# A change to a kernel

A Trainium2 kernel in raw Bass. Each change is traced through the code before it is run; then its result is given, and at the end why.

## The inputs

From the reference program:

~~~python
D_MODEL = 1024
BATCH = 1
SEQ = 4096
DEPTH = 1
CHUNK = 64
N_MIXERS = 4
HEAD_DIM = 64
W_MIX = D_MODEL
N_HEADS = W_MIX // HEAD_DIM
N_KV_HEADS = 4
KV_W = N_KV_HEADS * HEAD_DIM
SWA_WINDOW = 128
SWA_PREV_CHUNKS = SWA_WINDOW // CHUNK - 1
CHUNK_PREV = 8
REL_CLIP = 128
CONV_WIDTH = 3
N_MEM = 256
MEM_HEADS = 4
MEM_HEAD_DIM = 128
MEM_W = MEM_HEADS * MEM_HEAD_DIM
BRANCH_W = W_MIX + MEM_W
DECAY_LORA = 64
ICLR_LORA = 64
RWKV_HEADS = N_HEADS
RWKV_HEAD_DIM = HEAD_DIM
GN_EPS = 64e-5
NORM_EPS = 1e-6
NEG_INF = -1e30
P_A = 3 * W_MIX
P_B = W_MIX + 2 * KV_W
P_C = 3 * W_MIX
P_D = 3 * W_MIX + DECAY_LORA + ICLR_LORA
P_MIX = (P_A, P_B, P_C, P_D)
kernel_name = 'interleaved_chunk_causal_hybrid_trunk'
_drawn_inputs = setup_inputs
def setup_inputs(seed: int = 0) -> dict:
    key = jax.random.key(seed)
    ks = jax.random.split(key, 26)
    f32 = jnp.float32
    def nrm(k, shape, scale):
        return jax.random.normal(k, shape, f32) * scale
    n_a, n_b, n_c, n_d = _n_of(0), _n_of(1), _n_of(2), _n_of(3)
    extra = BRANCH_W + MEM_W
    return {
        'x': nrm(ks[0], (BATCH, SEQ, D_MODEL), 1.0),
        'mem': nrm(ks[1], (BATCH, N_MEM, D_MODEL), 1.0),
        'pre_norm': 1.0 + nrm(ks[2], (DEPTH, D_MODEL), 0.1),
        'post_norm': 1.0 + nrm(ks[3], (DEPTH, D_MODEL), 0.1),
        'mem_norm': 1.0 + nrm(ks[4], (DEPTH, D_MODEL), 0.1),
        'w_mem_kv': nrm(ks[5], (DEPTH, D_MODEL, 2 * MEM_W), D_MODEL ** -0.5),
        'w_out': nrm(ks[6], (DEPTH, BRANCH_W, D_MODEL), BRANCH_W ** -0.5),
        'w_in_a': nrm(ks[7], (n_a, D_MODEL, P_A + extra), D_MODEL ** -0.5),
        'conv_a': nrm(ks[8], (n_a, CONV_WIDTH, W_MIX), CONV_WIDTH ** -0.5),
        'w_in_b': nrm(ks[9], (n_b, D_MODEL, P_B + extra), D_MODEL ** -0.5),
        'sinks_b': nrm(ks[10], (n_b, N_HEADS), 1.0),
        'w_in_c': nrm(ks[11], (n_c, D_MODEL, P_C + extra), D_MODEL ** -0.5),
        'relbias_c': nrm(ks[12], (n_c, N_HEADS, 2 * REL_CLIP + 1), 0.5),
        'w_in_d': nrm(ks[13], (n_d, D_MODEL, P_D + extra), D_MODEL ** -0.5),
        'mu_d': jax.random.uniform(ks[14], (n_d, P_D), f32, 0.0, 1.0),
        'w0_d': jax.random.uniform(ks[15], (n_d, W_MIX), f32, -2.0, 4.0),
        'w2_d': nrm(ks[16], (n_d, DECAY_LORA, W_MIX), DECAY_LORA ** -0.5),
        'a0_d': nrm(ks[17], (n_d, W_MIX), 0.5),
        'a2_d': nrm(ks[18], (n_d, ICLR_LORA, W_MIX), ICLR_LORA ** -0.5),
        'kk_d': 0.85 + nrm(ks[19], (n_d, W_MIX), 0.1),
        'ka_d': 1.0 + nrm(ks[20], (n_d, W_MIX), 0.1),
        'rk_d': nrm(ks[21], (n_d, W_MIX), 0.1),
        'lnw_d': 1.0 + nrm(ks[22], (n_d, W_MIX), 0.1),
        'lnb_d': nrm(ks[23], (n_d, W_MIX), 0.02),
    }
def setup_inputs(seed=0):
    import zlib
    import numpy as np
    out = dict(_drawn_inputs(seed))
    spreads = {}
    factors = {'mem_norm': 7.083}
    for name, (base, spread) in spreads.items():
        noise = np.random.default_rng([zlib.crc32(name.encode()), seed]).standard_normal(out[name].shape)
        drawn = base * np.exp(spread * noise) if base else spread * noise
        out[name] = __import__('jax').numpy.asarray(drawn.astype(out[name].dtype))
    for name, factor in factors.items():
        out[name] = (out[name] * factor).astype(out[name].dtype)
    return out
~~~

## The kernel

This version passes the check below. Parts that the changes do not touch are left out, as marked.

~~~python
from contextlib import ExitStack
import concourse.bass as bass
from concourse import mybir
P = 128
D = 1024
SEQ = 4096
T = 512
NT = SEQ // T
SUB = T // P
KT = D // P
HK = KT // 2
CONV = 3
HALO = CONV - 1
MH = 4
HD = 128
NM = 256
# ... lines 17 to 19 left out
HALF = 512
EPS = 1e-6
SCALE = HD ** -0.5
MACROS = NT // 2
PAIRS = 20
PRODUCTS = 7
ALL_PAIRS = MACROS * PAIRS
STEPS = PAIRS * PRODUCTS
DIRECT = 2
UNITS0 = (PAIRS - DIRECT) * PRODUCTS
KINDS = ["m", "m"] + ["c", "u", "b", "g"] * 4 + ["q", "q"]
FIRST_C, FIRST_Q = 2, 18
LAST_ROWS = list(range(18, PAIRS)) + list(range(18))
# ... lines 33 to 39 stand in the diff
UNIT = 2 * HALF
X_AFTER = {2: 0, 3: 2, 4: 1, 5: 3}
OUT = MACROS
OUT_PAIRS = NT * SUB // 2
LAST_PAIR = ALL_PAIRS + OUT_PAIRS - 1
OUT_STEPS = [(ALL_PAIRS + j, r) for j in range(OUT_PAIRS) for r in range(PRODUCTS)]
HB = MH // 2
# ... lines 47 to 51 left out
SUMS_MACRO = MACROS - 2
# ... lines 53 to 55 left out
MW_AT = [15 + 3 * n + 3 * (n // PRODUCTS) for n in range(HB * PRODUCTS)]
# ... lines 57 to 85 left out
X11, X21, X22, X12 = range(4)
OUT_BLOCKS = (X21, X11, X12, X22)
FIRST_UNITS = [(p, x) for x in (X11, X21, X12, X22) for p in range(DIRECT)]
# ... lines 89 to 109 left out
def built_pair(p):
    if p < PAIRS:
        return p - DIRECT
    return PAIRS - DIRECT + (LATE.index(p) if p in LATE else DIRECT + p - ALL_PAIRS)
def pair_before(p):
    return LATE[-1] if p == ALL_PAIRS else PAIRS - 1 if p == LATE[0] else p - 1
def seven_to(p):
# ... lines 117 to 123 stand in the diff
    ACT = mybir.ActivationFunctionType
    AX = mybir.AxisListType
    with ExitStack() as ctx:
        base = -(-nc.sbuf_base // 64) * 64
        KB = 1024
        def at(name, offset, shape, dt=f32):
            return nc.alloc_sbuf_tensor_at(name, [P] + list(shape), dt, offset=base + offset)
        def sem(name):
            return ctx.enter_context(nc.semaphore(name))
# ... lines 133 to 136 left out
        X_AT = 140 * KB
        x_in = at("x_in", X_AT, [2, KT, T])
# ... lines 139 to 143 left out
        s1 = at("s1", U_AT, [T])
        p5 = at("p5", U_AT + 2 * KB, [T])
        u2 = at("u2", U_AT + 4 * KB, [T])
        st = at("st", U_AT + 6 * KB, [T])
# ... lines 148 to 154 stand in the diff
        ones = at("ones", C_AT, [P])
        ident = at("ident", C_AT + 512, [P])
        conv_w = at("conv_w", C_AT + 1024, [KT, CONV])
        z_halo = at("z_halo", C_AT + 1152, [KT, HALO])
        gains = at("gains", C_AT + 1216, [2, KT])
# ... lines 160 to 164 left out
        ysq = at("ysq", C_AT + 1440, [2, 2])
        yms = at("yms", C_AT + 1472, [2])
        ysd = at("ysd", C_AT + 1504, [2])
        yrs = at("yrs", C_AT + 1536, [2])
# ... lines 169 to 174 stand in the diff
        raw_kv = [raws[:, 0:2, :], raws[:, 2:4, :]]
        out_sums = raws[:, 0:4, :]
        k_hi = at("k_hi", X_AT, [MH, NM], f32r)
        k_lo = at("k_lo", X_AT + 4 * KB, [MH, NM], f32r)
# ... lines 179 to 196 left out
        x_res = [at(f"x_res{n}", X_AT + (8 + 4 * n) * KB, [D]) for n in range(2)]
        XP = len(x_res)
        junk = at("junk", S_AT, [2, HALF])
        psum = ctx.enter_context(nc.psum_tensor("banks", [P, 8, HALF], f32))
# ... lines 201 to 206 stand in the diff
        scores = psum[:, 4:6, :].rearrange("p a (b m) -> p (a b) m", b=2)
# ... lines 208 to 213 left out
        sums_kept = nc.dram_tensor("sums_kept", [4, P, HK, HALF], f32, kind="Internal").ap()
        mw_kept = nc.dram_tensor("mw_kept", [PRODUCTS, HB, P, 2, HALF], f32, kind="Internal").ap()
        g_kept = nc.dram_tensor("g_kept", [NT * SUB, 2, P, HK + HB, P], f32, kind="Internal").ap()
        consts_set = sem("consts_set")
# ... lines 218 to 224 stand in the diff
        q_kept_dma = sem("q_kept_dma")
        m_kept_dma = sem("m_kept_dma")
        g_kept_dma = sem("g_kept_dma")
        mem_dma = sem("mem_dma")
# ... lines 229 to 237 left out
        first_unit_lo = sem("first_unit_lo")
# ... lines 239 to 249 stand in the diff
        spread_done = sem("spread_done")
        normed = sem("normed")
# ... lines 252 to 311 left out
        Y11, Y12 = x_in[:, 0, 0:HK, :], x_in[:, 1, 0:HK, :]
        Y21, Y22 = x_in[:, 0, HK:, :], x_in[:, 1, HK:, :]
        Y_OF = [Y11, Y12, Y12, Y22, Y11, Y21, Y21]
        STAGE = [x_in[:, 0, 0:HK, :], x_in[:, 0, HK:, :]]
# ... lines 316 to 323 stand in the diff
            n = PLACE[p, x]
            if p >= ALL_PAIRS:
                return out_raws[:, x, :]
            return raws[:, n, :] if n < CHUNKS else sqt[:, n - CHUNKS, :]
        def raw_landed(eng, p, x):
            eng.wait_ge(raw_dma[PLACE[p, x]], 16 * TIMES[p, x])
        def raw_used(eng, p, x):
            if p < DIRECT:
                eng.wait_ge(first_unit_lo, FIRST_UNITS.index((p, x)) + 1)
            elif p >= ALL_PAIRS:
                eng.wait_ge(w_lo, BUILT[UNIT_OF[p, {X21: R3, X11: R7, X12: R2, X22: R4}[x]]] + 1)
            elif x in (X11, X21):
                eng.wait_ge(w_sum, sums_before(p, R7))
            else:
                eng.wait_ge(w_lo, BUILT[UNIT_OF[p, {X12: R2, X22: R4}[x]]] + 1)
        def mix_free(eng, p, tile):
            if p == ALL_PAIRS:
                eng.wait_ge(g_kept_dma, 32 * 4 * MACROS)
# ... lines 342 to 363 left out
        OF = {R3: 1, R7: 3, R2: 0, R4: 2}
# ... lines 365 to 373 left out
        def sums_before(p, r):
            if p >= ALL_PAIRS:
                return 4 * built_pair(p) + (R5, R6, R7, R3).index(r) + 1
# ... lines 377 to 384 stand in the diff
                if row_of(p) > FIRST_Q:
                    eng.wait_ge(q_kept_dma, 16 * (2 * m + 1))
                elif m < MACROS - 1:
# ... lines 388 to 397 left out
                eng.wait_ge(m_kept_dma, 16 * 2)
# ... lines 399 to 405 stand in the diff
                if (p, x) in WAS:
                    raw_used(sp, *WAS[p, x])
                if p < ALL_PAIRS:
                    src = w_in[row_of(p), x]
                else:
                    sub = 2 * (p - ALL_PAIRS) + (x in (X21, X22))
                    for h in range(2):
                        sp.wait_ge(mem_kept_dma[h], 16 * MH // 2 * (sub // SUB + 1))
                    sp.wait_ge(g_kept_dma, 32 * 4 * (sub // (2 * SUB) + 1))
                    src = flat(g_kept[sub, 1 * (x in (X22, X12))])
                sp.dma_start(raw(p, x), src).then_inc(raw_dma[PLACE[p, x]], 16)
            def load_x(n, m):
                tile, half = n % 2, n // 2
                sp.dma_start(x_in[:, tile, half * HK:(half + 1) * HK, :],
                             x_t[2 * m + tile][:, half * HK:(half + 1) * HK, :]).then_inc(x_dma[n], 16)
            def load_out(r):
                src = {R1: w_conv[0, :, 0:HK, :], R2: w_conv[0, :, HK:, :], R3: w_conv[1, :, HK:, :],
                       R7: sums_kept[0], R4: sums_kept[1], R5: sums_kept[2], R6: sums_kept[3]}[r]
                sp.dma_start(OUT_OF[r], src).then_inc(stage_dma[r % 2], 16)
# ... lines 425 to 442 left out
            def keep_unit(p, r):
                u = UNIT_OF[p, r]
                slot = u % SLOTS
# ... lines 446 to 464 stand in the diff
                keep_unit(p, r)
                if r == R1 and p < PAIRS - 1:
                    load_raw(p + 1, X11)
# ... lines 468 to 474 left out
            def load_kv(b):
                if b >= 2:
                    sp.wait_ge(w_lo, BUILT[KV_UNIT[b - 2, 1]] + 1)
                sp.dma_start(flat(raw_kv[b % 2]), w_kv[b]).then_inc(kv_dma[b % 2], 16)
# ... lines 479 to 565 left out
            sp.wait_ge(gated, 4 * 4 * MACROS)
# ... lines 567 to 585 left out
            for half in range(2):
                part = slice(half * HALF, (half + 1) * HALF)
                sp.wait_ge(y_final, n + half + 1)
                sp.dma_start(out[n * P:(n + 1) * P, part], x_res[n % XP][:, part]).then_inc(out_last, 16)
            sp.wait_ge(out_last, 32)
        @block.gpsimd
        def _(pool):
            pool.dma_start(gains[:], in_gains).then_inc(small_dma, 16)
            pool.dma_start(conv_w[:], conv).then_inc(small_dma, 16)
            pool.memset(ones[:], 1.0).then_inc(consts_set, 1)
            pool.memset(eps[:], EPS).then_inc(consts_set, 1)
            pool.memset(z_halo[:], 0.0).then_inc(consts_set, 1)
            pool.memset(ident[:], 0.0).then_inc(consts_set, 1)
# ... lines 599 to 604 stand in the diff
                m, i, kind = p // PAIRS, row_of(p), kind_of(p)
# ... lines 606 to 625 left out
            def out_sums_in(k):
# ... lines 627 to 630 left out
                for tile in range(2):
                    pool.dma_start(out_sums[:, 2 * tile:2 * tile + 2, :], w_conv[tile, :, k:KT:HK, :]).then_inc(out_raw_dma, 16)
# ... lines 633 to 635 left out
            def memory_rows_in(k):
                if k:
                    pool.wait_ge(mw_lo, PRODUCTS * k)
                else:
                    pool.wait_ge(w_lo, BUILT[UNIT_OF[LATE[-1], R4]] + 1)
                for tile in range(2):
                    pool.dma_start(out_sums[:, 2 * tile:2 * tile + 2, :], w_mem[tile, :, k:MH:HB, :]).then_inc(mw_raw_dma, 16)
            def memory_rows_out(n):
                pool.wait_ge(mw_lo, n + 1)
# ... lines 645 to 658 stand in the diff
                    if k:
                        out_sums_out(k - 1)
                    if k < HK:
# ... lines 662 to 667 stand in the diff
                    if step == WEIGH_AT[n] + 1:
# ... lines 669 to 675 left out
            pool.dma_start(post_gain[:], post_g).then_inc(post_dma, 16)
# ... lines 677 to 679 left out
            for n in range(NT * SUB - 1):
                pool.wait_ge(y_final, n + 1)
                pool.dma_start(out[n * P:(n + 1) * P, :], x_res[n % XP][:]).then_inc(out_dma[n % XP], 16)
                if n + 2 < NT * SUB:
                    load_residual(n + 2)
            for n in range(XP):
# ... lines 686 to 713 stand in the diff
                if n == 0:
# ... lines 715 to 723 left out
                nc.scalar.activation(dst, src, ACT.Copy).then_inc(w_hi, 1)
# ... lines 725 to 742 left out
            def operand_hi(m, r):
# ... lines 744 to 749 left out
                elif r == R1:
                    act.wait_ge(normed, normed_for(m, "11"))
# ... lines 752 to 755 left out
                elif r == R3:
                    act.wait_ge(normed, normed_for(m, "22"))
                elif r == R2:
                    act.wait_ge(normed, normed_for(m, "21"))
# ... lines 760 to 764 left out
            def evacuate(p, r):
# ... lines 766 to 798 left out
                if kind in "mg" and r in (R3, R7, R2, R4):
# ... lines 800 to 803 left out
                    if r == R4:
                        if kind == "g" and conv_group(p):
                            act.wait_ge(gated, 4 * conv_group(p))
                        dst, src = (st[:] if kind == "g" else mix[:, OF[r], :]), a
                    else:
                        act.wait_ge({R3: c12_done, R7: c22_done, R2: c11_done}[r], seven_to(p))
                        src = temp(p, r)
# ... lines 811 to 818 left out
            def memory_rows_hi(n):
# ... lines 820 to 828 left out
                src = out_sums[:, (0, 3, 1, 2, 3, 0, 1)[i], :]
                nc.scalar.activation(mw_split[n % 2][:, 0, :], src, ACT.Copy).then_inc(mw_hi, 1)
# ... lines 831 to 837 left out
            def soften(n):
# ... lines 839 to 841 left out
                for s in range(SUB):
                    nc.scalar.activation(probs[:, n % 2, s, :], scores[:, s, :], ACT.Exp, scale=SCALE, bias=nmax[:, s:s + 1],
                                         accum_out=rsum[:, s:s + 1]).then_inc(exp_done, 1)
# ... lines 845 to 850 left out
            def attention(step):
# ... lines 852 to 856 left out
                for n in range(HEADS):
                    if step == SCORE_AT[n] + 1:
                        if n + 1 < HEADS:
# ... lines 860 to 875 stand in the diff
                if step + 1 in KV_AT:
                    for half in range(2):
                        kv_hi(KV_AT.index(step + 1), half)
# ... lines 879 to 882 left out
            def first_outputs(n):
                p, f, t, bank = first_output(n)
                act.wait_ge(first_done, (5 if n < 4 else 9) + n)
                dst = mix[:, 2 * f + t, :] if p == 0 else zb[:, 2 * f + t, HALO:]
# ... lines 887 to 907 stand in the diff
# ... lines 908 to 923 left out
            for p in range(DIRECT, ALL_PAIRS):
                m, i = divmod(p, PAIRS)
                for r in range(PRODUCTS):
                    step = i * PRODUCTS + r
# ... lines 928 to 934 stand in the diff
# ... lines 935 to 939 left out
                    if m == SUMS_MACRO and step in MW_AT:
                        memory_rows_hi(MW_AT.index(step))
                    if m and step == R1:
                        operand_hi(m, R2)
# ... lines 944 to 954 stand in the diff
            def norm_root(n):
# ... lines 956 to 966 left out
                nc.scalar.activation(flat(junk), flat(mix[:, n % 2 * 2:n % 2 * 2 + 2, :]), ACT.Square,
                                     accum_out=ysq[:, n % 2, 0:1]).then_inc(ysq_done, 1)
# ... lines 969 to 984 left out
            act.wait_ge(ysd_done, NT * SUB - 2)
            nc.scalar.activation(junk[:, 0, :], mix[:, 3, :], ACT.Square, accum_out=ysq[:, 1, 0:1]).then_inc(ysq_done, 1)
            act.wait_ge(unit_done, ALL_UNITS)
            nc.scalar.activation(junk[:, 1, :], bank_a[LAST_PAIR % 2], ACT.Square,
                                 accum_out=ysq[:, 1, 1:2]).then_inc(ysq_done, 1)
            act.wait_ge(ysq_done, NT * SUB + 1)
            act.wait_ge(bias_done, 1)
            act.wait_ge(yrs_done, NT * SUB - 2)
# ... lines 993 to 1017 stand in the diff
                    dve.wait_ge(normed, normed_for(m, "12"))
                    dst, a, b = Y12, Y12, Y11
                elif n == 1:
                    dve.wait_ge(normed, normed_for(m, "22"))
# ... lines 1022 to 1048 left out
            def memory_rows_lo(n):
                src = out_sums[:, (0, 3, 1, 2, 3, 0, 1)[n % PRODUCTS], :]
# ... lines 1051 to 1130 left out
            def add(p, r):
# ... lines 1132 to 1136 left out
                elif r == R7:
                    dve.wait_ge(p5_done, seven_to(p))
                    src, done = bank_a[p % 2], c22_done
                else:
                    dve.wait_ge(s1_done, seven_to(p))
                    src, done = bank_b, c11_done
# ... lines 1143 to 1152 left out
            def use(p, r):
                kind, n, group = kind_of(p), OF[r], conv_group(p)
                if r != R4:
                    src = temp(p, r)
                elif kind == "g":
                    src = st[:]
                else:
                    dve.wait_ge(unit_done, UNIT_OF[p, R4] + 1)
                    src = bank_a[p % 2]
# ... lines 1162 to 1166 left out
                if kind == "u":
                    dst, done = zb[:, n, HALO:], z_done
                    if r == R4:
                        dve.wait_ge(copied, count("qcy", p))
                else:
                    dst, done = mix[:, n, :], (b_used if kind == "b" else gated)
# ... lines 1173 to 1175 left out
            def convolve(p, n):
# ... lines 1177 to 1204 left out
                nc.vector.scalar_tensor_tensor(out=dst, in0=z[:, 0:T], scalar=w[:, 0:1], in1=dst,
                                               op0=ALU.mult, op1=ALU.add).then_inc(tap0_done, 1)
# ... lines 1207 to 1209 left out
            def row_maxima(n):
                dve.wait_ge(scores_done, n + 1)
                if n:
                    dve.wait_ge(exp_done, n * SUB)
# ... lines 1214 to 1216 left out
            def soften(n):
                dve.wait_ge(exp_done, (n + 1) * SUB)
                nc.vector.reciprocal(rinv[:], rsum[:]).then_inc(rinv_done, 1)
                dve.wait_ge(rinv_done, n + 1)
                for s in range(SUB):
                    row = probs[:, n % 2, s, :]
                    nc.vector.tensor_scalar(row, row, rinv[:, s:s + 1], None, ALU.mult).then_inc(probs_done, 1)
# ... lines 1224 to 1234 left out
            def attention(step):
# ... lines 1236 to 1247 left out
                for n in range(HEADS):
# ... lines 1249 to 1268 stand in the diff
                    nc.vector.tensor_tensor(mem_lo[:], mem_in[:], mem_hi[:].bitcast(f32),
                                            ALU.subtract).then_inc(mem_lo_done, 1)
                if step + 1 in KV_AT:
                    for half in range(2):
# ... lines 1273 to 1315 stand in the diff
            nc.vector.tensor_tensor(hop_lo[:, R6, :, :], Y12, hop_hi[:, R6, :, :].bitcast(f32),
# ... lines 1317 to 1330 left out
            for p in range(DIRECT, ALL_PAIRS):
                m, i = divmod(p, PAIRS)
                kind = kind_of(p)
                for r in range(PRODUCTS):
                    step = i * PRODUCTS + r
# ... lines 1336 to 1342 stand in the diff
                        add(p, r)
# ... lines 1344 to 1374 left out
                        token_sum(m, 3)
# ... lines 1376 to 1386 stand in the diff
                        if step == 99:
                            token_sum(m + 1, 0)
                    if m + 1 == MACROS:
                        memory(p, r, step)
            def finish(n):
                one = slice(n % 2, n % 2 + 1)
                y, row = flat(mix[:, n % 2 * 2:n % 2 * 2 + 2, :]), x_res[n % XP][:]
# ... lines 1394 to 1402 left out
                nc.vector.tensor_tensor(row, y, row, ALU.add).then_inc(y_final, 1)
# ... lines 1404 to 1418 left out
            n, row = NT * SUB - 1, x_res[(NT * SUB - 1) % XP]
            dve.wait_ge(c22_done, seven_to(LAST_PAIR))
            dve.wait_ge(ysq_done, n + 1)
            nc.vector.tensor_scalar(y_bias[:], ysq[:, 1, 0:1], 1.0 / D, EPS, ALU.mult, ALU.add).then_inc(bias_done, 1)
# ... lines 1423 to 1429 left out
            for half in range(2):
                part = row[:, half * HALF:(half + 1) * HALF]
                dve.wait_ge(y_gained, 2)
                nc.vector.scalar_tensor_tensor(out=part, in0=mix[:, 2 + half, :], scalar=yrs[:, 1:2], in1=part,
                                               op0=ALU.mult, op1=ALU.add).then_inc(y_final, 1)
        @block.tensor
        def _(pe):
            def product(dst, left, right, first, last):
                (a, b), (c, d) = left, right
# ... lines 1439 to 1460 stand in the diff
                    return out_slots[n % OUT_SLOTS][:, 0, :], out_slots[n % OUT_SLOTS][:, 1, :]
# ... lines 1462 to 1477 left out
            def memory_rows(p, r, k):
                if r in STREAMED:
                    pe.wait_ge(mw_stream_dma[k], 16 * (STREAM.index((p - ALL_PAIRS, r)) + 1))
                    rows = mw_stream
                else:
                    if p == ALL_PAIRS and k == 0:
                        pe.wait_ge(mw_rows_dma[r], 16)
                    rows = mw_kept_rows[r]
# ... lines 1486 to 1539 left out
            def score(n):
                h = n % MH
                pe.wait_ge(q_lo_done, n + 1)
                if n:
                    pe.wait_ge(exp_done, n * SUB)
# ... lines 1545 to 1550 left out
            def turn(n):
                pe.wait_ge(probs_done, (n + 1) * SUB)
# ... lines 1553 to 1565 left out
            def multiply_first(n):
# ... lines 1567 to 1569 left out
                if n < len(FIRST_UNITS):
                    pe.wait_ge(first_unit_lo, n + 1)
# ... lines 1572 to 1581 left out
            def warm(n):
                for _ in range(n):
# ... lines 1584 to 1596 stand in the diff
            for n in range(4, len(FIRST)):
                multiply_first(n)
            for p in range(DIRECT, ALL_PAIRS):
                m, i = divmod(p, PAIRS)
# ... lines 1601 to 1617 stand in the diff
                            if step == TURN_AT[n]:
# ... lines 1619 to 1626 left out
def kernel(**inputs):
# ... lines 1628 to 1630 left out
    w_in = np.asarray(inputs["w_in_a"])[0]
    w_out = np.asarray(inputs["w_out"])[0]
    w_kv = np.asarray(inputs["w_mem_kv"])[0]
# ... lines 1634 to 1643 left out
    ins = {
# ... lines 1645 to 1650 stand in the diff
        "w_in": np.stack([pair(c) for c in cols]),
        "w_kv": np.stack([columns(w_kv, b * P).reshape(P, 2 * HALF) for b in range(MH)]
                         + list(w_kv[:, MH * HD:].reshape(MH, 2, P, HALF).transpose(0, 2, 1, 3).reshape(MH, P, 2 * HALF))),
# ... lines 1654 to 1665 left out
~~~

## The check

Each version is built for the chip and then run in the instruction-level simulator with its race detector on. The run must end, and the outputs must be finite and agree with the reference within bounds. A version can fail by a data race, a semaphore race, a deadlock, NaN or inf, wrong values, a read of memory that it has not written, or a refusal by the build. The simulator fills memory that was never written with NaN and refuses most reads of bytes that still belong to an earlier tile. The race detector takes semaphore waits and drains, with what follows from them, as order. Queue order serves between TensorE's matmuls and transposes, except in the row-tile case below; on another engine it does not order a compute instruction's write after an earlier compute instruction's read, whatever the distance. It also counts as data races, when nothing orders them, two engines on one PSUM bank and 32-partition quadrant, reads included; two matmuls from different row tiles of one tiling mode into one bank and quadrant; and two Pool instructions in which different Q7 cores both read or both write the same 16 partitions, the cores being counted from each operand's start partition. A wait on an engine's compute instruction covers its earlier compute instructions. Most reads of SBUF or PSUM bytes last written under another tensor's name are refused, padding included.

## Change 1, to the kernel above

~~~diff
--- before.py
+++ after.py
@@ -33,7 +33,7 @@
 SECOND_ROWS = list(range(DIRECT, 18)) + list(range(DIRECT)) + list(range(18, PAIRS))
 LATE = [PAIRS + SECOND_ROWS.index(n) for n in range(DIRECT)]
 LATE_RAW_AT = 96
-WARM = (32, 5, 12)
+WARM = (40, 12)
 R1, R5, R6, R3, R7, R2, R4, M0 = range(PRODUCTS + 1)
 SLOTS = 4
 CHUNKS = 6
@@ -117,7 +117,7 @@
     return p + 1 - DIRECT
 def hop_count(m, r):
     return (R2, M0, R3, R5, R6, R7, R4).index(r) + 1 if m == 0 else m * PRODUCTS + r + 1
-def trunk(nc, x, x_t, mem, in_gains, post_g, conv, w_in, w_kv, w_conv, w_mem, out):
+def trunk(nc, x, x_t, mem, mem_x, in_gains, post_g, conv, w_in, w_kv, w_conv, w_mem, out):
     f32 = mybir.dt.float32
     f32r = mybir.dt.float32r
     ALU = mybir.AluOpType
@@ -148,7 +148,9 @@
         Q_AT = U_AT + 8 * KB
         sqt = at("sqt", Q_AT, [2, T])
         acc = at("acc", Q_AT + 4 * KB, [T])
-        first_sq = at("first_sq", 56 * KB, [2, KT, T])
+        first_rows = at("first_rows", 56 * KB, [2, SUB, D])
+        row = at("row", Q_AT, [D])
+        rs_wide = at("rs_wide", Q_AT + 4 * KB, [T])
         S_AT = Q_AT + 6 * KB
         st_w = at("st_w", S_AT, [2, HALF])
         C_AT = S_AT + 4 * KB
@@ -169,6 +171,7 @@
         tok_sd = at("tok_sd", C_AT + 1568, [2, SUB])
         tok_rs = at("tok_rs", C_AT + 1600, [2, SUB])
         y_bias = at("y_bias", C_AT + 1632, [1])
+        tok_sq = at("tok_sq", C_AT + 1664, [2, SUB])
         mem_in = at("mem_in", X_AT, [KT, NM])
         mem_hi = at("mem_hi", X_AT + 8 * KB, [KT, NM], f32r)
         mem_lo = at("mem_lo", X_AT + 16 * KB, [KT, NM], f32r)
@@ -201,6 +204,7 @@
         bank_a = [psum[:, 0, :], psum[:, 1, :]]
         bank_x = psum[:, 2, :]
         bank_b = psum[:, 3, :]
+        rs_kept = nc.dram_tensor("rs_kept", [NT + 1, T], f32, kind="Internal").ap()
         spread_rs = [psum[:, 4, :], psum[:, 5, :]]
         kv_out = psum[:, 5, 0:NM]
         v_out = psum[:, 6:8, :]
@@ -218,7 +222,6 @@
         small_dma = sem("small_dma")
         post_dma = sem("post_dma")
         x_dma = [sem(f"x_dma{n}") for n in range(4)]
-        first_x_dma = [sem(f"first_x_dma{n}") for n in range(2)]
         raw_dma = [sem(f"raw_dma{n}") for n in range(CHUNKS + 2 + 4)]
         slot_dma = [sem(f"slot_dma{n}") for n in range(SLOTS)]
         slot_kept = [sem(f"slot_kept{n}") for n in range(SLOTS)]
@@ -239,11 +242,11 @@
         first_hop_hi = sem("first_hop_hi")
         first_hop_lo = sem("first_hop_lo")
         first_done = sem("first_done")
-        first_sq_done = sem("first_sq_done")
-        first_added = sem("first_added")
-        sq_done = sem("sq_done")
-        acc_done = sem("acc_done")
-        sums_done = sem("sums_done")
+        first_row_dma = [[sem(f"first_row_dma{t}{c}") for c in range(SUB)] for t in range(2)]
+        row_dma = sem("row_dma")
+        squared = sem("squared")
+        rs_out_dma = sem("rs_out_dma")
+        rs_wide_dma = sem("rs_wide_dma")
         sd_done = sem("sd_done")
         rs_done = sem("rs_done")
         diag_done = sem("diag_done")
@@ -316,8 +319,6 @@
         OUT_OF = [STAGE[n % 2] for n in range(PRODUCTS)]
         def flat(ap):
             return ap.rearrange("p a b -> p (a b)")
-        def sums_of(tile):
-            return first_sq[:, tile, 0, :] if tile < 2 else acc[:]
         def diag_of(tile):
             return st if tile == 1 else acc
         def raw(p, x):
@@ -377,8 +378,6 @@
             return 4 * built_pair(p) + min(r, 4)
         def conv_group(p):
             return (p // PAIRS) * 4 + (row_of(p) - FIRST_C) // 4
-        def added_before(tile):
-            return (tile - 2) * (KT - 1)
         def zb_free(eng, p):
             m = p // PAIRS
             if kind_of(p) == "q":
@@ -399,7 +398,13 @@
         def normed_for(m, block):
             return 2 * KT * m + ("11", "21", "12", "22").index(block) * HK + HK
         def prefetch_steps(m):
-            return (41, 51, 63), (69, 79, 91)
+            return (41, 52, 63), (69, 80, 91)
+        def rows_of(tile, c):
+            if tile < 2:
+                return x[tile * T + c * P:tile * T + (c + 1) * P, :]
+            if tile == NT:
+                return mem_x.rearrange("(p c) d -> p c d", c=NM // P)[:, c, :]
+            return x[tile * T:(tile + 1) * T, :].rearrange("(p c) d -> p c d", c=SUB)[:, c, :]
         @block.sync
         def _(sp):
             def load_raw(p, x):
@@ -446,19 +451,23 @@
                 sp.wait_ge(w_lo, BUILT[u] + 1)
                 sp.dma_start(w_split[row_of(p) * PRODUCTS + r],
                              flat(slots[:, slot, :, :].bitcast(f32))).then_inc(slot_kept[slot], 16)
-            for half in range(2):
-                for part, done in enumerate((first_x_dma[half], x_dma[2 * half])):
-                    two = slice(HK * half + 2 * part, HK * half + 2 * part + 2)
-                    sp.dma_start(x_in[:, 0, two, :], x_t[0][:, two, :]).then_inc(done, 16)
+            def load_first_rows(tile):
+                for c in range(SUB):
+                    sp.dma_start(first_rows[:, tile, c, :], rows_of(tile, c)).then_inc(first_row_dma[tile][c], 16)
+            load_first_rows(0)
+            load_x(0, 0)
             for p in range(DIRECT):
                 load_raw(p, X11)
+            load_x(2, 0)
+            for p in range(DIRECT):
+                load_raw(p, X21)
+            load_first_rows(1)
+            for p in range(DIRECT):
+                load_raw(p, X12)
             load_x(1, 0)
             for p in range(DIRECT):
-                load_raw(p, X21)
+                load_raw(p, X22)
             load_x(3, 0)
-            for x in (X12, X22):
-                for p in range(DIRECT):
-                    load_raw(p, x)
             for x in (X11, X21, X22, X12):
                 load_raw(DIRECT, x)
             for p, r in ORDER[:UNITS0]:
@@ -599,6 +608,29 @@
             pool.wait_ge(consts_set, 4)
             pool.affine_select(out=ident[:], in_=ident[:], compare_op=ALU.not_equal, fill=1.0, base=0,
                                pattern=[[-1, P]], channel_multiplier=1).then_inc(consts_set, 1)
+            def load_row(tile, c):
+                if tile == 2 and c == 0:
+                    pool.wait_ge(first_unit_lo, len(FIRST_UNITS))
+                pool.wait_ge(squared, SUB * tile + c)
+                pool.dma_start(row[:], rows_of(tile, c)).then_inc(row_dma, 16)
+            def spread_wide(tile, n=T):
+                pool.wait_ge(rs_done, tile + 1)
+                pool.dma_start(rs_kept[tile, 0:n].rearrange("(p c) -> p c", p=P), tok_rs[:, tile % 2, 0:n // P]).then_inc(rs_out_dma, 16)
+                pool.wait_ge(rs_out_dma, 16 * (tile - 1))
+                pool.wait_ge(normed, KT * tile)
+                pool.dma_start(rs_wide[:, 0:n], rs_kept[tile, 0:n].partition_broadcast(P)).then_inc(rs_wide_dma, 16)
+            def rows(m, step):
+                for half, (squares, roots, norms) in enumerate(prefetch_steps(m)):
+                    tile = 2 * (m + 1) + half
+                    if step == squares - 11:
+                        load_row(tile, 0)
+                    for c in range(1, SUB):
+                        if step == squares + 3 * c - 2:
+                            load_row(tile, c)
+                    if step == roots + 2:
+                        spread_wide(tile)
+                if m == MACROS - 2 and step == 100:
+                    load_row(NT, 0)
             def kept_as(kept, m, f):
                 return kept[m, 2 * f:2 * f + 2].rearrange("f t p n -> p (f t) n")
             def keep(p):
@@ -645,14 +677,14 @@
                 pool.dma_start(mw_kept[MW_ORDER[n % PRODUCTS], n // PRODUCTS], mw_split[n % 2][:].bitcast(f32)).then_inc(mw_kept_dma[n % 2], 16)
             for p in range((MACROS - 1) * PAIRS):
                 m, i = divmod(p, PAIRS)
-                if m == SUMS_MACRO:
-                    if i == 0:
-                        memory_rows_in(0)
-                    for n, step in enumerate(MW_AT):
-                        if step // PRODUCTS == i:
-                            memory_rows_out(n)
-                            if n == PRODUCTS - 1:
-                                memory_rows_in(1)
+                if m == SUMS_MACRO and i == 0:
+                    memory_rows_in(0)
+                for step in range(PRODUCTS * i, PRODUCTS * (i + 1)):
+                    if m == SUMS_MACRO and step in MW_AT:
+                        memory_rows_out(MW_AT.index(step))
+                        if MW_AT.index(step) == PRODUCTS - 1:
+                            memory_rows_in(1)
+                    rows(m, step)
                 keep(p)
                 if m == SUMS_MACRO and i in SUMS_AFTER:
                     k = SUMS_AFTER.index(i)
@@ -662,6 +694,10 @@
                         out_sums_in(k)
             for step in range(PAIRS * PRODUCTS):
                 p, r = divmod(step, PRODUCTS)
+                if step == 2:
+                    load_row(NT, 1)
+                if step == 7:
+                    spread_wide(NT, NM)
                 if r == R5 and p:
                     keep((MACROS - 1) * PAIRS + p - 1)
                 for n in range(HEADS):
@@ -686,28 +722,20 @@
                 pool.wait_ge(out_dma[n], 16 * len(range(n, NT * SUB - 1, XP)))
         @block.scalar
         def _(act):
-            def first_squares(tile, k):
-                if tile == 0 and k % HK == 0:
-                    act.wait_ge(first_x_dma[k // HK], 16)
-                else:
-                    act.wait_ge(x_dma[tile + 2 * (k // HK)], 16)
-                nc.scalar.activation(first_sq[:, tile, k:k + 2, :], x_in[:, tile, k:k + 2, :],
-                                     ACT.Square).then_inc(first_sq_done, 1)
-            def square(tile, k):
-                src = x_in[:, tile % 2, k, :]
-                act.wait_ge(x_dma[tile % 2 + 2 * (k // HK)], 16 * (tile // 2 + 1))
-                if k == 0:
-                    act.wait_ge(spread_done, tile)
-                    nc.scalar.activation(acc[:], src, ACT.Square).then_inc(sq_done, 1)
-                else:
-                    if added_before(tile) + k > 2:
-                        act.wait_ge(acc_done, added_before(tile) + k - 2)
-                    nc.scalar.activation(sqt[:, k % 2, :], src, ACT.Square).then_inc(sq_done, 1)
+            def square(tile, c):
+                if tile < 2:
+                    src = first_rows[:, tile, c, :]
+                    act.wait_ge(first_row_dma[tile][c], 16)
+                else:
+                    src = row[:]
+                    act.wait_ge(row_dma, 16 * (SUB * (tile - 2) + c + 1))
+                    act.wait_ge(sd_done, tile - 1)
+                nc.scalar.activation(src, src, ACT.Square, accum_out=tok_sq[:, tile % 2, c:c + 1]).then_inc(squared, 1)
             def root(tile, n=T):
-                act.wait_ge(sums_done, tile + 1)
+                act.wait_ge(squared, SUB * tile + n // P)
                 if tile >= 2:
                     act.wait_ge(rs_done, tile - 1)
-                nc.scalar.activation(tok_sd[:, tile % 2, 0:n // P], spread_rs[tile % 2][:, 0:n // P], ACT.Sqrt,
+                nc.scalar.activation(tok_sd[:, tile % 2, 0:n // P], tok_sq[:, tile % 2, 0:n // P], ACT.Sqrt,
                                      scale=1.0 / D, bias=eps[:]).then_inc(sd_done, 1)
             def build_hi(u, src):
                 slot, n = u % SLOTS, u - FIRST_OUT
@@ -860,16 +888,8 @@
                             query(n + 1)
                         soften(n)
             def memory(p, r, step):
-                if 6 <= step < 6 + KT // 2:
-                    for k in (2 * (step - 6), 2 * (step - 6) + 1):
-                        act.wait_ge(mem_dma, 16)
-                        if k == 0:
-                            act.wait_ge(spread_done, NT)
-                            nc.scalar.activation(acc[:, 0:NM], mem_in[:, k, :], ACT.Square).then_inc(sq_done, 1)
-                        else:
-                            if k > 2 or added_before(NT):
-                                act.wait_ge(acc_done, added_before(NT) + max(k - 2, 0))
-                            nc.scalar.activation(sqt[:, k % 2, 0:NM], mem_in[:, k, :], ACT.Square).then_inc(sq_done, 1)
+                if step in (1, 4):
+                    square(NT, step // 4)
                 if step == 15:
                     act.wait_ge(normed, NT * KT + KT)
                     nc.scalar.activation(mem_hi[:], mem_in[:], ACT.Copy).then_inc(mem_hi_done, 1)
@@ -887,21 +907,19 @@
                 nc.scalar.activation(dst, bank, ACT.Silu).then_inc(silu_done, 1)
             act.wait_ge(consts_set, 5)
             nc.scalar.activation(ysd[:, 0:1], eps[:], ACT.Sqrt)
-            for k in range(0, KT, 2):
-                first_squares(0, k)
+            for c in range(SUB):
+                square(0, c)
+            root(0)
             first_units_hi(X11)
-            for k in range(0, HK, 2):
-                first_squares(1, k)
-            root(0)
-            for k in range(HK, KT, 2):
-                first_squares(1, k)
             for half in range(2):
                 two = slice(2 * half, 2 * half + 2)
                 act.wait_ge(normed, 2 * half + 2)
                 nc.scalar.activation(hop_hi[:, R1, two, :], Y11[:, two, :], ACT.Copy).then_inc(first_hop_hi, 1)
             first_units_hi(X21)
+            for c in range(SUB):
+                square(1, c)
+            root(1)
             first_units_hi(X12)
-            root(1)
             operand_hi(0, R2)
             first_units_hi(X22)
             act.wait_ge(normed, normed_for(0, "12"))
@@ -928,7 +946,7 @@
                     if m + 1 == MACROS:
                         if step - 1 in KV_AT:
                             keys_values(KV_AT.index(step - 1))
-                        if step == 12:
+                        if step == 5:
                             root(NT, NM)
                         attention(step)
                     evacuate(p, r)
@@ -944,11 +962,11 @@
                     if m and step == R6:
                         operand_hi(m, R4)
                     if m + 1 < MACROS:
-                        for half, (squares, sums, norms) in enumerate(prefetch_steps(m)):
+                        for half, (squares, roots, norms) in enumerate(prefetch_steps(m)):
                             tile = 2 * (m + 1) + half
-                            if 0 <= step - squares < KT:
-                                square(tile, step - squares)
-                            if step == sums + 1:
+                            if step in range(squares, squares + 3 * SUB, 3):
+                                square(tile, (step - squares) // 3)
+                            if step == roots:
                                 root(tile)
                     else:
                         memory(p, r, step)
@@ -993,25 +1011,26 @@
             nc.scalar.activation(ysd[:, 1:2], ysq[:, 1, 1:2], ACT.Sqrt, scale=1.0 / D, bias=y_bias[:]).then_inc(ysd_done, 1)
         @block.vector
         def _(dve):
-            def add_square(tile, k, n=T):
-                dve.wait_ge(sq_done, (tile - 2) * KT + k + 1)
-                if k > 1:
-                    dve.wait_ge(acc_done, added_before(tile) + k - 1)
-                nc.vector.tensor_tensor(acc[:, 0:n], sqt[:, k % 2, 0:n], acc[:, 0:n], ALU.add).then_inc(acc_done, 1)
             def inverse(tile, n=T):
                 dve.wait_ge(sd_done, tile + 1)
-                if tile >= 2:
-                    dve.wait_ge(diag_done, SUB * (tile - 1))
+                if tile >= 4:
+                    dve.wait_ge(rs_out_dma, 16 * (tile - 3))
                 rs = tok_rs[:, tile % 2, :]
                 nc.vector.reciprocal(rs[:, 0:n // P], tok_sd[:, tile % 2, 0:n // P]).then_inc(rs_done, 1)
+                if tile >= 2:
+                    return
                 dve.wait_ge(rs_done, tile + 1)
                 for c in range(n // P):
                     nc.vector.tensor_scalar(diag_of(tile)[:, c * P:(c + 1) * P], ident[:], rs[:, c:c + 1], None,
                                             ALU.mult).then_inc(diag_done, 1)
             def norm(tile, k):
-                dve.wait_ge(spread_done, tile + 1)
-                row = x_in[:, tile % 2, k, :]
-                nc.vector.scalar_tensor_tensor(out=row, in0=row, scalar=gains[:, 0, k:k + 1], in1=spread_rs[tile % 2],
+                if tile < 2:
+                    dve.wait_ge(spread_done, tile + 1)
+                else:
+                    dve.wait_ge(rs_wide_dma, 16 * (tile - 1))
+                    dve.wait_ge(x_dma[tile % 2 + 2 * (k // HK)], 16 * (tile // 2 + 1))
+                y = x_in[:, tile % 2, k, :]
+                nc.vector.scalar_tensor_tensor(out=y, in0=y, scalar=gains[:, 0, k:k + 1], in1=spread_rs[tile] if tile < 2 else rs_wide[:],
                                                op0=ALU.mult, op1=ALU.mult).then_inc(normed, 1)
             def token_sum(m, n):
                 if n == 0:
@@ -1249,20 +1268,12 @@
                     if step == SCORE_AT[n] + 2:
                         soften(n)
             def memory(p, r, step):
-                if 7 <= step < 7 + KT // 2:
-                    for k in (2 * (step - 7), 2 * (step - 7) + 1):
-                        if k == 0:
-                            continue
-                        dve.wait_ge(sq_done, (NT - 2) * KT + k + 1)
-                        if k > 1:
-                            dve.wait_ge(acc_done, added_before(NT) + k - 1)
-                        nc.vector.tensor_tensor(acc[:, 0:NM], sqt[:, k % 2, 0:NM], acc[:, 0:NM],
-                                                ALU.add).then_inc(acc_done, 1)
                 if 13 <= step < 15:
-                    dve.wait_ge(spread_done, NT + 1)
+                    dve.wait_ge(rs_wide_dma, 16 * (NT - 1))
+                    dve.wait_ge(mem_dma, 16)
                     for k in range(HK * (step - 13), HK * (step - 13) + HK):
-                        row = mem_in[:, k, :]
-                        nc.vector.scalar_tensor_tensor(out=row, in0=row, scalar=gains[:, 1, k:k + 1], in1=spread_rs[NT % 2][:, 0:NM],
+                        y = mem_in[:, k, :]
+                        nc.vector.scalar_tensor_tensor(out=y, in0=y, scalar=gains[:, 1, k:k + 1], in1=rs_wide[:, 0:NM],
                                                        op0=ALU.mult, op1=ALU.mult).then_inc(normed, 1)
                 if step == 16:
                     dve.wait_ge(mem_hi_done, 1)
@@ -1273,43 +1284,32 @@
                         kv_lo(KV_AT.index(step + 1), half)
             dve.wait_ge(small_dma, 32)
             dve.wait_ge(consts_set, 5)
-            def add_first(tile, n):
-                sums = first_sq[:, tile, 0:2, :]
-                if n < HK:
-                    dve.wait_ge(first_sq_done, tile * HK + n + 1)
-                if n > 1:
-                    dve.wait_ge(first_added, tile * HK + n - 1)
-                if n < HK:
-                    nc.vector.tensor_tensor(sums, sums, first_sq[:, tile, 2 * n:2 * n + 2, :], ALU.add).then_inc(first_added, 1)
-                else:
-                    nc.vector.tensor_tensor(sums[:, 0, :], sums[:, 0, :], sums[:, 1, :], ALU.add).then_inc(first_added, 1)
             def first_units_lo(x):
                 for p in range(DIRECT):
                     hi, lo = first_unit(p, x)
                     dve.wait_ge(first_unit_hi, FIRST_UNITS.index((p, x)) + 1)
                     nc.vector.tensor_tensor(lo, raw(p, x), hi.bitcast(f32), ALU.subtract).then_inc(first_unit_lo, 1)
-            for n in range(1, HK + 1):
-                add_first(0, n)
+            inverse(0)
             first_units_lo(X11)
-            inverse(0)
-            add_first(1, 1)
             for k in range(HK):
+                if k == 0:
+                    dve.wait_ge(x_dma[0], 16)
                 norm(0, k)
             for half in range(2):
                 two = slice(2 * half, 2 * half + 2)
                 dve.wait_ge(first_hop_hi, half + 1)
                 nc.vector.tensor_tensor(hop_lo[:, R1, two, :], Y11[:, two, :], hop_hi[:, R1, two, :].bitcast(f32),
                                         ALU.subtract).then_inc(first_hop_lo, 1)
-            add_first(1, 2)
             first_units_lo(X21)
-            for n in range(3, HK + 1):
-                add_first(1, n)
+            dve.wait_ge(x_dma[2], 16)
             for k in range(HK, KT):
                 norm(0, k)
+            inverse(1)
             first_units_lo(X12)
-            inverse(1)
             operand_lo(0, R2)
             first_units_lo(X22)
+            dve.wait_ge(x_dma[1], 16)
+            dve.wait_ge(x_dma[3], 16)
             for k in range(KT):
                 norm(1, k)
             dve.wait_ge(hop_hi_done, hop_count(0, M0))
@@ -1336,7 +1336,7 @@
                     if m + 1 == MACROS:
                         if step - 1 in KV_AT:
                             keys_values(KV_AT.index(step - 1))
-                        if step == 12:
+                        if step == 6:
                             inverse(NT, NM)
                         attention(step)
                     if r in (R3, R7, R2):
@@ -1376,11 +1376,9 @@
                     if m and step == R3:
                         operand_lo(m, R4)
                     if m + 1 < MACROS:
-                        for half, (squares, sums, norms) in enumerate(prefetch_steps(m)):
+                        for half, (squares, roots, norms) in enumerate(prefetch_steps(m)):
                             tile = 2 * (m + 1) + half
-                            if 0 < step - 1 - squares < KT:
-                                add_square(tile, step - 1 - squares)
-                            if step == sums + 2:
+                            if step == roots + 1:
                                 inverse(tile)
                             if 0 <= step - norms < KT:
                                 norm(tile, step - norms)
@@ -1439,22 +1437,9 @@
                 nc.tensor.matmul(dst, a, c, start=first, stop=False, skip_group_check=True)
                 nc.tensor.matmul(dst, a, d, start=False, stop=False, skip_group_check=True)
                 return nc.tensor.matmul(dst, b, c, start=False, stop=last, skip_group_check=True)
-            def sum_columns(tile, n=T):
-                for c in range(n // P):
-                    op = nc.tensor.matmul(spread_rs[tile % 2][:, c:c + 1], sums_of(tile)[:, c * P:(c + 1) * P], ones[:, 0:1],
-                                          start=True, stop=True)
-                op.then_inc(sums_done, 1)
-            def sum_first(tile):
-                pe.wait_ge(first_added, (tile + 1) * HK)
-                sum_columns(tile)
-            def sum_tokens(tile, n=T):
-                pe.wait_ge(acc_done, added_before(tile + 1))
-                pe.wait_ge(normed, 2 * KT * (tile // 2))
-                sum_columns(tile, n)
-            def spread(tile, n=T):
-                pe.wait_ge(diag_done, SUB * tile + n // P)
-                nc.tensor.matmul(spread_rs[tile % 2][:, 0:n], ones[:], diag_of(tile)[:, 0:n], start=True,
-                                 stop=True).then_inc(spread_done, 1)
+            def spread(tile):
+                pe.wait_ge(diag_done, SUB * (tile + 1))
+                nc.tensor.matmul(spread_rs[tile], ones[:], diag_of(tile)[:], start=True, stop=True).then_inc(spread_done, 1)
             def unit(u):
                 n = u - FIRST_OUT
                 if n >= 0:
@@ -1584,13 +1569,10 @@
                     nc.tensor.matmul(psum[:, 7, 0:P], ones[:], ones[:], start=True, stop=True)
             pe.wait_ge(consts_set, 5)
             warm(WARM[0])
-            sum_first(0)
+            spread(0)
             warm(WARM[1])
-            spread(0)
-            warm(WARM[2])
             multiply_first(0)
             multiply_first(1)
-            sum_first(1)
             multiply_first(2)
             multiply_first(3)
             spread(1)
@@ -1601,17 +1583,7 @@
                 for r in range(PRODUCTS):
                     step = i * PRODUCTS + r
                     multiply(p, r)
-                    if m + 1 < MACROS:
-                        for half, (squares, sums, norms) in enumerate(prefetch_steps(m)):
-                            if step == sums:
-                                sum_tokens(2 * (m + 1) + half)
-                            if step == norms - 1:
-                                spread(2 * (m + 1) + half)
-                    else:
-                        if step == 11:
-                            sum_tokens(NT, NM)
-                        if step == 12:
-                            spread(NT, NM)
+                    if m + 1 == MACROS:
                         if step in KV_AT:
                             keys_values(KV_AT.index(step))
                         for n in range(HEADS):
@@ -1645,6 +1617,7 @@
         "x": np.asarray(inputs["x"])[0],
         "x_t": np.asarray(inputs["x"])[0].reshape(NT, T, KT, P).transpose(0, 3, 2, 1),
         "mem": np.asarray(inputs["mem"])[0].reshape(NM, KT, P).transpose(2, 1, 0),
+        "mem_x": np.asarray(inputs["mem"])[0],
         "in_gains": np.stack([np.asarray(inputs[g])[0].reshape(KT, P).T for g in ("pre_norm", "mem_norm")], axis=1),
         "post_g": np.repeat(np.asarray(inputs["post_norm"]).reshape(1, D), P, axis=0),
         "conv": np.asarray(inputs["conv_a"])[0].reshape(CONV, KT, P).transpose(2, 1, 0),
~~~

### Trace

1. Hunks in order.
- `WARM` goes from three entries to two. `mem_x` joins the signature and the `ins` dict, both directly after `mem`.
- `first_rows` replaces `first_sq` at 56 KB. `row` is laid over `sqt`, `rs_wide` over `acc`; `tok_sq` is new at `C_AT + 1664`.
- DRAM `rs_kept` is new. Seven semaphores go; `first_row_dma` (8), `row_dma`, `squared`, `rs_out_dma` and `rs_wide_dma` come.
- Sync reorders its first loads. Pool gains `load_row`, `spread_wide` and `rows`.
- ACT squares token rows with `accum_out`. DVE `norm` reads `rs_wide` for tile >= 2. PE loses its column sums and keeps `spread` for tiles 0 and 1.

2. Sizes. `first_rows` is 2·4·1024·4 = 32 KiB, and `first_sq` was 2·8·512·4 = 32 KiB. `row` is 4 KiB, exactly `sqt`; `rs_wide` is 2 KiB, exactly `acc`. `tok_sq` is 32 bytes from 1664; `y_bias` at 1632 is 4 bytes, so they are apart. What lies after 1696 is left out. Semaphores grow by five net. `WARM[0]` and `WARM[1]` are the only printed uses.

3. Is the token order right? For tile < 2, `rows_of` gives partition p token c·128+p. The diagonal block c times `ones` puts `rs[p,c]` in column c·128+p: consistent. For tile >= 2 the view `"(p c) d -> p c d"` gives token 4p+c. `rs_kept[tile, 0:n].rearrange("(p c) -> p c", p=P)` stores at 4p+c, and the broadcast reads it linearly: consistent. For `mem_x`, c=2, n//P=2 and token 2p+c: consistent. Row NT=8 exists in `[NT + 1, T]`, and only 0:256 is written and read there.

4. Name capture: does `rows_of` see the tensor `x`? The `for x in (X11, ...)` loop sits inside `_(sp)`, so it is local there. `rows_of` closes over the argument of `trunk`. In DVE, `n, row = ...` makes `row` local, and `norm` and `memory` now use `y`, so neither depends on it. ACT's `square` needs the outer `row`; no printed ACT line rebinds it.

5. First phase, as a possible cycle. ACT: squares 0..3, `root(0)` waits `squared` 4. DVE `inverse(0)` waits `sd_done` 1, writes four diagonals. PE `spread(0)` waits `diag_done` 4. DVE `norm(0,0..3)` waits `spread_done` 1 and `x_dma[0]`. ACT waits `normed` 2 and 4 for `hop_hi`, then X21, then squares of tile 1, `root(1)`. DVE meanwhile does X21, norms 4..7 after `x_dma[2]`, then `inverse(1)` on `sd_done` 2. X12 follows on both. PE reaches `spread(1)` after `multiply_first(3)`, needing `diag_done` 8. DVE issues `inverse(1)` and the X12 and R2 work before `norm(1)`. No cycle on the printed lines.

6. Does dropping `diag_done` from `inverse` for tiles 2 and 3 leave a DVE write after an earlier DVE read unordered? The reciprocal of tile 2 writes `tok_rs[:, 0]`, read by tile 0's diagonals. Queue order does not count there. But `norm(0)` waited `spread_done` 1, and PE raised it after `pe.wait_ge(diag_done, SUB * (tile + 1))` = 4. Tile 3 likewise goes through `spread_done` 2 and `diag_done` 8. From tile 4, `rs_out_dma` 16·(tile−3): tile 4 waits 16, the store of tile 2; tile 8 waits 80, the fifth store, tile 6. Closed.

7. `row` reuse. Its first load is at step 30 of macro 0, after `first_unit_lo` 8, so all first raws in `sqt` have been consumed, and after `squared` 8. Load (2,1) waits 9, the square of (2,0). ACT waits `row_dma` 16 for (2,0), 16·24 for (7,3), 16·26 for (8,1). Each load follows the preceding square, which waited for the preceding load, so no count can be met by another DMA's early increments. The Trainium skill's DMA page warns of exactly that sharing; here one transfer is in flight at a time.

8. `tok_sq` and `tok_sd` reuse. `square` waits `sd_done` tile−1: tile 2 waits 1, so `root(0)` has read the column. `root(tile)` waits `squared` 4·tile+4, or 34 for memory, and `rs_done` tile−1, so the reciprocal two tiles back has read `tok_sd`. Closed.

9. `rs_wide`. For tile 2, Pool waits `rs_done` 3, stores, waits `rs_out_dma` 16, then `normed` 16, then loads. PE's read of `acc` as diagonal 0 preceded `norm(0)`, so it is covered. Tile 3 waits `normed` 24, tile 2's last norm; tile 8 waits 64. Readers wait 16·(tile−1): 16 for tile 2, 112 for memory. The DRAM read follows the full completion count of its store, which the Trainium skill's DMA page asks for. The bytes are read under the name `rs_wide`, last written under it.

10. Pool as a new link: can it stall ACT for ever? Pool runs `rows` for each step, then `keep(p)`. Half 0: loads at 30, 42, 45, 48; squares at 41, 44, 47, 50; root 52, inverse 53, `spread_wide` 54, norms 63..70. Half 1: loads at 58, 70, 73, 76; squares 69, 72, 75, 78; root 80, spread 82, norms 91..98.
The tight point is step 42: it stands after `keep(5)`, pair 5 being a `g` pair ending at step 41, and ACT needs the row at step 44. ACT calls `evacuate(p, r)` before `square`, so everything pair 5 needs from ACT has been issued. The body of `keep` is left out; the last macro also issues `keep(p-1)` at R5 of the next pair. Step 70 after `keep(9)` with the square at 72 has the same shape.

11. Macro 2 adds `memory_rows_out`. At step 42 (n=8) it waits `mw_lo` 9, fed by ACT `memory_rows_hi(8)` at step 42, ahead of the square at 44. At 48 (n=10) the `hi` is at 48, ahead of the square at 50. The waits of `out_sums_in` and `out_sums_out` are left out; they stand between Pool's pairs and remain a possible stall, not a shown one.

12. Last macro. `load_row(NT, 0)` at step 100 of macro 2 waits `squared` 32, reached at step 78. Squares are at steps 1 and 4, with the second load at Pool step 2 after `squared` 33. `root` at 5 stands after the step-4 square in ACT's order; `inverse` at 6; Pool spreads at 7; DVE norms at 13 and 14. `keep` at R5 first comes at step 8, after the spread. DVE now waits `mem_dma` itself before touching `mem_in`. Closed.

13. `x_in`. ACT no longer waits `x_dma`, but `norm` waits `x_dma[tile%2 + 2*(k//HK)]` at 16·(tile//2+1). At the start `x_dma[0]` and `x_dma[2]` each get one 16, as the count for tile 2 (32) needs. `norm(1)` is preceded by waits on `x_dma[1]` and `x_dma[3]`.

14. The 56 KB region. The last use of `first_rows` is `square(1,3)`; `root(1)` waits `squared` 8 before ACT's X12 and R2 writes, and DVE's `inverse(1)` carries it onward. X11, X21 and R1 were already live beside tile 1's squares before the change. PSUM banks 4 and 5 lose users: the removed column sums and spreads take their accesses along.

15. Weighing. The riskiest new access is the broadcast into `rs_wide` under DVE's reads, closed by `pool.wait_ge(normed, KT * tile)`. Next is Pool's place in the chain, closed on printed steps by one to two steps of slack. The residue is unseen: `keep`, `out_sums_*`, and other users of the `acc` bytes. No fault was found, so the forecast is a pass, with deadlock the likeliest miss.

Verdict before the run: it passes the check (chance of passing: 74 in 100).

### Result

The version passed the check.

## Why change 1 passed

A near version deadlocked:

~~~text
DeadlockException: Deadlock detected!
simulate(): machine quiescent with 30 timeline(s) still parked — deadlock:
  core 0 I-14851: parked on SemWait { wait: SyncWait { sync_type: semaphore, id: 165, ant_name: Some("s1_done"), wait_mode: sem_ge_imm, wait_value: Some(46), wait_reg: None }, receive_overhead_ns: 29 }
  core 0 I-2324: parked on SemWait { wait: SyncWait { sync_type: semaphore, id: 190, ant_name: Some("mw_lo"), wait_mode: sem_ge_imm, wait_value: Some(10), wait_reg: None }, receive_overhead_ns: 8 }
[cut]
~~~

From that version to this one:

~~~diff
--- before.py
+++ after.py
@@ -620,17 +620,16 @@
                 pool.wait_ge(normed, KT * tile)
                 pool.dma_start(rs_wide[:, 0:n], rs_kept[tile, 0:n].partition_broadcast(P)).then_inc(rs_wide_dma, 16)
-            def rows(m, i):
-                for step in range(PRODUCTS * i, PRODUCTS * (i + 1)):
-                    for half, (squares, roots, norms) in enumerate(prefetch_steps(m)):
-                        tile = 2 * (m + 1) + half
-                        if step == squares - 11:
-                            load_row(tile, 0)
-                        for c in range(1, SUB):
-                            if step == squares + 3 * c - 2:
-                                load_row(tile, c)
-                        if step == roots + 2:
-                            spread_wide(tile)
-                    if m == MACROS - 2 and step == 100:
-                        load_row(NT, 0)
+            def rows(m, step):
+                for half, (squares, roots, norms) in enumerate(prefetch_steps(m)):
+                    tile = 2 * (m + 1) + half
+                    if step == squares - 11:
+                        load_row(tile, 0)
+                    for c in range(1, SUB):
+                        if step == squares + 3 * c - 2:
+                            load_row(tile, c)
+                    if step == roots + 2:
+                        spread_wide(tile)
+                if m == MACROS - 2 and step == 100:
+                    load_row(NT, 0)
             def kept_as(kept, m, f):
                 return kept[m, 2 * f:2 * f + 2].rearrange("f t p n -> p (f t) n")
@@ -679,13 +678,12 @@
             for p in range((MACROS - 1) * PAIRS):
                 m, i = divmod(p, PAIRS)
-                if m == SUMS_MACRO:
-                    if i == 0:
-                        memory_rows_in(0)
-                    for n, step in enumerate(MW_AT):
-                        if step // PRODUCTS == i:
-                            memory_rows_out(n)
-                            if n == PRODUCTS - 1:
-                                memory_rows_in(1)
-                rows(m, i)
+                if m == SUMS_MACRO and i == 0:
+                    memory_rows_in(0)
+                for step in range(PRODUCTS * i, PRODUCTS * (i + 1)):
+                    if m == SUMS_MACRO and step in MW_AT:
+                        memory_rows_out(MW_AT.index(step))
+                        if MW_AT.index(step) == PRODUCTS - 1:
+                            memory_rows_in(1)
+                    rows(m, step)
                 keep(p)
                 if m == SUMS_MACRO and i in SUMS_AFTER:
~~~

The easiest place to break is macro 2, where Pool serves two chains in one queue. `MW_AT` gives n = 8, 9, 10 at steps 42, 45, 48, all in pair 6. The loads of `row` for c = 1, 2, 3 (squares at 41) fall on the same steps.

The near version ran all of pair 6's `memory_rows_out` calls before `rows(m, i)`. `memory_rows_out(9)` waits `mw_lo` 10, which needs ACT's `memory_rows_hi(9)` at step 45. ACT is held at step 44, where `square` waits `row_dma` for the load that Pool has not issued. The park of I-2324 on `mw_lo` 10 matches that wait, though the message names no engine. The `s1_done` 46 park is likely downstream; its increment is not printed, so this is not shown.

The passing loop goes step by step: `memory_rows_out(MW_AT.index(step))`, then `rows(m, step)`. At 42, rows out 8 is followed by load c = 1; ACT passes 44, reaches 45, and `mw_lo` 10 can arrive.

The deciding rule comes from the code: Pool's blocking wait holds back every later instruction in its stream, so no wait that needs a later step of ACT may stand ahead of a load that ACT needs before that step. The simulator's pass shows nothing about the chip.

The trace in hindsight. The forecast was right. Step 11 decided it: it sets `memory_rows_out` at 42 and 48 against the squares at 44 and 50. It omits n = 9 at 45, the wait that parked in the near version; the same argument closes it (hi at 45, load at 45, square at 47). 

Steps 10 and 11 left open the bodies of `keep`, `out_sums_in` and `out_sums_out`; the pass settles that they do not stall this build in the simulator. Steps 7 and 14 rest on left-out lines (`PLACE`, and the layout around 56 KB); the pass found no race there. Step 2 left open what lies after `tok_sq`.

To carry over. When a change adds loads to a queue that already carries waits on another engine's later steps, merge the two by step and check that no wait for step s stands ahead of a load the other engine needs before s.
